# A change to a kernel

A Trainium2 kernel in Tile for eight cores. Each change is traced through the code before it is run; then its result is given, and at the end why.

## The inputs

From the reference program:

~~~python
D_MODEL = 1024
BATCH = 1
SEQ = 256
DEPTH = 2
N_MIXERS = 2
N_LAYERS_A = (DEPTH + 1) // 2
N_LAYERS_B = DEPTH // 2
A_HEADS = 16
A_HEAD_DIM = D_MODEL // A_HEADS
A_GROUPS = ((128, 1), (512, 4), (2048, 16))
A_N_GROUPS = len(A_GROUPS)
A_PAD = A_GROUPS[-1][0]
Q_BLOCK = 128
B_INNER = 2 * D_MODEL
B_HEADS = 4
B_HEAD_DIM = B_INNER // B_HEADS
B_CONV = 4
B_QKV_BLOCK = 4
B_CHUNK = 128
D_FF = 4 * D_MODEL
PLE_DIM = 256
EPS = 1e-6
NEG_INF = -1e30
kernel_name = 'hybrid_dilated_attn_mlstm_trunk'
_first_inputs = setup_float32
~~~

The reference program's inputs, by name, type and shape, before any split over the cores:

~~~text
x: bfloat16 [1, 256, 1024]
p: bfloat16 [2, 1, 256, 256]
a_norm: bfloat16 [1, 1024]
a_w_qkv: bfloat16 [1, 1024, 9216]
a_q_gain: bfloat16 [1, 3, 64]
a_k_gain: bfloat16 [1, 3, 64]
a_w_o: bfloat16 [1, 1024, 1024]
b_norm: bfloat16 [1, 1024]
b_w_up: bfloat16 [1, 1024, 4096]
b_conv_w: bfloat16 [1, 4, 2048]
b_conv_b: bfloat16 [1, 2048]
b_w_q: bfloat16 [1, 512, 4, 4]
b_w_k: bfloat16 [1, 512, 4, 4]
b_w_v: bfloat16 [1, 512, 4, 4]
b_w_gate: bfloat16 [1, 6144, 8]
b_b_gate: bfloat16 [1, 8]
b_h_gain: bfloat16 [1, 2048]
b_skip: bfloat16 [1, 2048]
b_w_down: bfloat16 [1, 2048, 1024]
mlp_norm: bfloat16 [2, 1024]
mlp_w1: bfloat16 [2, 1024, 4096]
mlp_w2: bfloat16 [2, 4096, 1024]
ple_norm: bfloat16 [2, 1024]
ple_w_gate: bfloat16 [2, 1024, 1024]
ple_w_proj: bfloat16 [2, 256, 1024]
~~~

## The kernel

This version passes the check below.

~~~python
import numpy as np
import ml_dtypes
import concourse.bass as bass
from concourse import mybir
from concourse.libnrt import PhysicalAddress
from concourse.replica_groups import get_dma_mask_from_physical, logical_to_physical_core_id
from concourse.dve_ops import TENSOR_TENSOR_REDUCE, TENSOR_TENSOR_REDUCE_ADD_MIN
ALL = ("core_a", "core_b", "hbm")
PAIR = ("core_a", "core_b")
G = [list(range(8))]
EPS = 1e-6
DUMP = None
def input_shard_spec():
    return {
        "mlp_w1": (None, None, ALL),
        "mlp_w2": (None, ALL, None),
        "b_conv_w": (None, None, PAIR),
        "b_conv_b": (None, PAIR),
        "b_h_gain": (None, ALL),
        "b_skip": (None, ALL),
        "b_w_q": (None, PAIR, None, None),
        "b_w_k": (None, PAIR, None, None),
        "b_w_v": (None, PAIR, None, None),
    }
def _consts():
    p = np.arange(128)
    def tt(b):
        return 4 * (p // 2) + 2 * b + p % 2
    BIG = 1e30
    def block(bq, bk, window, dil):
        d = tt(bq)[:, None] - tt(bk)[None, :]
        ok = (d >= 0) & (d <= window) & (d % dil == 0)
        return np.where(ok, d, BIG)
    dist = np.concatenate(
        [
            block(0, 1, 128, 1),
            block(0, 0, 128, 1),
            block(0, 0, 512, 4),
            block(0, 0, 2048, 16),
            block(1, 0, 128, 1),
        ],
        axis=1,
    )
    causal = np.where(p[None, :] >= p[:, None], 0.0, BIG)
    causal = np.concatenate([causal, np.zeros((128, 128))], axis=1)
    blk = (p[:, None] // 4 == np.arange(32)[None, :]).astype(np.float32)
    cb = np.concatenate([dist, causal, blk], axis=1).astype(ml_dtypes.bfloat16)
    cc = np.zeros((8, 128, 4), np.float32)
    for c in range(8):
        for j in range(2):
            h = 2 * c + j
            cc[c, :, j] = -8.0 * 2.0 ** (-8.0 * (h + 1) / 16)
        g = np.arange(64) % 8
        cc[c, :64, 2] = g == c // 2
        cc[c, :64, 3] = g == 4 + c // 2
    return cb, cc
def kernel(tc, ins, outs):
    E = mybir.EngineType
    with tc.tile_pool(name="sb", bufs=1) as wp, tc.tile_pool(
        name="ps", bufs=7, space=bass.MemoryType.PSUM
    ) as pp, tc.tile_pool(name="pw", bufs=1, space=bass.MemoryType.PSUM) as wpp, tc.manual_schedule(engines={E.PE, E.Activation, E.DVE, E.Pool, E.SP}):
        _body(tc, ins, outs, wp, pp, wpp)
TAGS = dict(
    qkT="t4a", h16="t4c", dw="t4c", xr="t4d", BD="t4d",
    sc00="t2a", sc01="t2b", sc10="t2c", sc11="t2d", pc2="t2a", pc3="t2b", pz="t2c", sgz="t2d",
    bias="t5", xmp="t5", qk="t6", xc="t6", vb="t2g", xo="t2g",
    Wd1="WQ", WQ="WQ", Wo="Wo", Wd0="Wo", wg0="wg", wg1="wg", w1_0="w1", w1_1="w1", w2_0="w2", w2_1="w2",
    wpj0="wpj", wpj1="wpj", pr0="pr", pr1="pr", hT0_m0="hT0", hT0_b="hT0", hT0_m1="hT0", hT1_m0="hT1", hT1_b="hT1", hT1_m1="hT1", fin0="t4b", fin1="t4a", a0="a", a1="a",
    x5="xg_m0", pps1="pps0", x5p="x2p", VA="VR", VR="VR",
    junk="jk", junk2="jk2", jk="jk", PT="jk2",
    P00="t1a", l1="t1a", P01="t1b", lf="t1b", P10="t1c", F="t1c", P11="t1d", bs="t1d",
    pts00="t1e", Nm="t1e", pts01="t1f", mt="t1f", v="t15", ar="t15",
)
def _body(tc, ins, outs, wp, pp, wpp):
    nc = tc.nc
    bf, f16, f32, f32r = mybir.dt.bfloat16, mybir.dt.float16, mybir.dt.float32, mybir.dt.float32r
    A = mybir.ActivationFunctionType
    O = mybir.AluOpType
    act, dve, pe, pool, sp = nc.scalar, nc.vector, nc.tensor, nc.gpsimd, nc.sync
    out = outs[0]
    SYNC = mybir.DependencyInfo(mybir.DependencyClass.Sync, mybir.DependencyReason.DATA)
    def dump(name, ap):
        if DUMP is not None:
            DUMP(tc, name, ap)
    cb_np, cc_np = _consts()
    cb_d = nc.inline_tensor(cb_np, name="c_b")
    cc_d = nc.inline_tensor(cc_np, name="c_c")
    def sb(name, shape, dt):
        return wp.tile(shape, dt, name=name, tag=TAGS.get(name, name))
    def bank(shape, dt=f32):
        return pp.tile(shape, dt, name="bank", tag="b")
    def load(dst, src, after=None):
        i = sp.dma_start(out=dst, in_=src)
        if after is not None:
            tc.add_manual_dep(i.ins, after.ins.name, SYNC, reason="bulk gate")
        return i
    act.preload_act_table_set("natural_log_exp_and_others")
    xr = sb("xr", [128, 2, 1024], bf)
    xv = ins["x"][0].rearrange("(u b e) d -> b u e d", b=2, e=2)
    VA = sb("VA", [1, 1024], bf)
    load(xr[:, 0, :], xv[0])
    load(VA[:], ins["a_norm"][:, :])
    load(xr[:, 1, :], xv[1])
    pid = sp.snap(sp.partition_id())
    wqkv = ins["a_w_qkv"][0].rearrange("(k p) (g w n) -> g w p k n", p=128, g=3, w=3)
    WQt = sb("WQ", [128, 9, 8, 128], bf)
    WQ = {}
    order = [(0, 0), (0, 1), (1, 0), (1, 1), (2, 0), (2, 1), (0, 2), (1, 2), (2, 2)]
    def load_wqkv(gw):
        g, w = gw
        t = WQt[:, g * 3 + w, :, :]
        load(t, wqkv[g, w][:, :, bass.ds(pid * 128, 128)])
        WQ[gw] = t
    load_wqkv(order[0])
    QG = sb("QG", [6, 64], bf)
    load(QG[0:3, :], ins["a_q_gain"][0])
    load(QG[3:6, :], ins["a_k_gain"][0])
    for gw in order[1:6]:
        load_wqkv(gw)
    cb = sb("cb", [128, 928], bf)
    load(cb[:], cb_d[:, :])
    cc = sb("cc", [128, 4], f32)
    load(cc[:], cc_d[bass.ds(pid, 1), :, :].rearrange("a p n -> (a p) n"))
    for gw in order[6:]:
        load_wqkv(gw)
    xo = sb("xo", [32, 1024], bf)
    load(xo[:], ins["x"][0][bass.ds(pid * 32, 32), :])
    VR = sb("VR", [5, 1024], bf)
    load(VR[0:2, :], ins["mlp_norm"][:, :])
    load(VR[2:4, :], ins["ple_norm"][:, :])
    load(VR[4:5, :], ins["b_norm"][:, :])
    Wo = sb("Wo", [128, 8, 1024], bf)
    wov = ins["a_w_o"][0].rearrange("(k p) n -> p k n", p=128)
    for j in range(4):
        load(Wo[:, 2 * j : 2 * j + 2, :], wov[:, 2 * j : 2 * j + 2, :])
    pr0 = sb("pr0", [32, 256], bf)
    load(pr0[:], ins["p"][0, 0][bass.ds(pid * 32, 32), :])
    dist = cb[:, 0:640]
    causal = cb[:, 640:896]
    blkm = cb[:, 896:928]
    onesb = sb("onesb", [128, 256], bf)
    pool.memset(onesb[:], 1.0)
    identb_ = sb("identb", [128, 128], bf)
    pool.affine_select(
        out=identb_[:], in_=onesb[:, 0:128], pattern=[[-1, 128]], compare_op=O.is_equal, fill=0.0, base=0, channel_multiplier=1
    )
    identb = identb_[:]
    onesf = sb("onesf", [128, 256], f32)
    pool.memset(onesf[:], 1.0)
    blk1f = sb("blk1f", [128, 128], f32)
    pool.memset(blk1f[:], 0.0)
    pool.memset(blk1f[0:64, 0:64], 1.0)
    pool.memset(blk1f[64:128, 64:128], 1.0)
    epst = sb("epst", [128, 1], f32)
    pool.memset(epst[:], EPS)
    eps64 = sb("eps64", [128, 1], f32)
    pool.memset(eps64[:], EPS / 4096)
    lneps = sb("lneps", [128, 1], f32)
    pool.memset(lneps[:], float(np.log(512 * EPS)))
    ident16 = sb("ident16", [128, 128], f16)
    pool.tensor_copy(ident16[:], identb)
    ident64 = sb("ident64", [128, 128], f16)
    pool.tensor_scalar_mul(ident64[:], identb, 64.0)
    blk1 = sb("blk1", [128, 128], f32r)
    dve.tensor_copy(blk1[:], blk1f[:])
    bias = sb("bias", [128, 2, 640], f32)
    wbank = wpp.tile([128, 256], f32, name="wbank")
    def warm(n):
        for _ in range(n):
            pe.matmul(wbank[:, 0:256], identb, onesb[:], start=True, stop=True)
    ppid = pool.snap(pool.partition_id())
    spar = pool.snap(ppid % 2)
    poth = pool.snap(256 - spar * 256)
    pown = pool.snap(spar * 256)
    CV = sb("CV", [4, 256], bf)
    HS = sb("HS", [2, 256], bf)
    junk = sb("junk", [128, 1024], bf)
    junk2 = sb("junk2", [128, 1024], bf)
    ms = sb("ms", [128, 2], f32)
    r64 = sb("r64", [128, 2], f32)
    dgx = sb("dgx", [128, 2, 128], f16)
    warm(9)
    gvp = bank([128, 8, 2], bf)
    for k in range(8):
        pe.transpose(gvp[:, k, 0:1], VA[:, k * 128 : k * 128 + 128], identb[0:1, 0:1])
    ga = sb("ga", [128, 8], f32)
    dve.tensor_scalar(ga[:], gvp[:, :, 0], 1.0 / 64, None, O.mult)
    act.activation(junk[:], xr[:, 0, :], A.Square, accum_out=ms[:, 0:1])
    dve.custom_op(
        TENSOR_TENSOR_REDUCE, out=junk2[:], in0=xr[:, 1, :], in1=xr[:, 1, :], s0=0.0, s1=1.0, accum_out=ms[:, 1:2]
    )
    xT = [bank([128, 2, 256]) for _ in range(4)]
    for b in range(2):
        act.activation(r64[:, b : b + 1], ms[:, b : b + 1], A.Ln, scale=1.0 / (1024 * 4096), bias=eps64[:])
        act.activation(r64[:, b : b + 1], r64[:, b : b + 1], A.Exp, scale=-0.5)
        act.activation(dgx[:, b, :], identb, A.Copy, scale=r64[:, b : b + 1])
        warm(2 - b)
        for k in range(8):
            pe.matmul(
                xT[k // 2][:, k % 2, b * 128 : b * 128 + 128],
                xr[:, b, k * 128 : k * 128 + 128],
                dgx[:, b, :],
                start=True,
                stop=True,
                skip_group_check=True,
            )
    h16 = sb("h16", [128, 8, 256], f16)
    KO = (0, 2, 1, 3, 4, 6, 5, 7)
    for k in KO:
        if k // 2 % 2 == 0:
            act.activation(h16[:, k, :], xT[k // 2][:, k % 2, :], A.Copy, scale=ga[:, k : k + 1])
        else:
            dve.tensor_scalar_mul(h16[:, k, :], xT[k // 2][:, k % 2, :], ga[:, k : k + 1])
    qk = sb("qk", [128, 2, 3, 256], f32r)
    qg = sb("qg", [128, 6], f32)
    PS, sqs, sqi = {}, {}, []
    def proj(i, mid):
        g, w = order[i]
        PS[i] = bank([128, 2, 256])
        for n, k in enumerate(KO):
            if n == 6:
                mid()
            pe.matmul(PS[i][:, 0, :], WQ[g, w][:, k, :], h16[:, k, :], start=(n == 0), stop=(n == 7), skip_group_check=True)
    def sq_of(i):
        sqs[i] = sb("sq%d" % (i % 2), [128, 256], f32r)
        sqi.append(act.activation(sqs[i][:], PS[i][:, 0, :], A.Square, scale=0.125))
    def ss_of(i):
        pe.matmul(PS[i][:, 1, :], blk1[:], sqs[i][:], start=True, stop=True, skip_group_check=True)
    def qk_of(i):
        g, w = order[i]
        rs = sb("rs%d" % (i % 2), [128, 256], f32)
        act.activation(rs[:], PS[i][:, 1, :], A.Ln, bias=epst[:])
        act.activation(rs[:], rs[:], A.Exp, scale=-0.5)
        dve.scalar_tensor_tensor(
            qk[:, w, g, :], PS[i][:, 0, :], qg[:, w * 3 + g : w * 3 + g + 1], rs[:], O.mult, O.mult
        )
    def gains():
        qgp = bank([128, 8], bf)
        for j in range(2):
            pe.transpose(qgp[j * 64 : j * 64 + 64, 0:6], QG[:], identb[0:6, 0:6])
        dve.tensor_copy(qg[:], qgp[:, 0:6])
    for i in range(6):
        proj(i, (lambda: ss_of(i - 1)) if i else (lambda: None))
        sq_of(i)
        if i:
            qk_of(i - 1)
        if i == 4:
            for j in range(2):
                dve.tensor_scalar_mul(bias[:, j, :], dist, cc[:, j : j + 1])
        if i == 0:
            gains()
        if i == 3:
            g_l = sqi[-1]
    og = sb("og", [128, 8, 32], f16)
    og_cm = tc.collective(replica_groups=G, shared_outs=[og[:]], sems=1)
    og_cc = og_cm.__enter__()
    first = []
    def sld(out, in_):
        i = pool.dma_start(out=out, in_=in_)
        if not first:
            tc.add_manual_dep(i.ins, g_l.ins.name, SYNC, reason="small loads gate")
            first.append(i)
    CB = sb("CB", [1, 256], bf)
    BW = sb("BW", [128, 3, 4, 4], bf)
    WG = sb("WG", [128, 3, 2, 8], bf)
    BG = sb("BG", [8, 1], bf)
    for j, n in enumerate(("b_w_q", "b_w_k", "b_w_v")):
        wv = ins[n][0].rearrange("b j k -> (b j) k")
        sld(out=BW[:, j, 0:2, :], in_=wv[bass.ds(pown, 256), :].rearrange("(c p) k -> p c k", p=128))
        sld(out=BW[:, j, 2:4, :], in_=wv[bass.ds(poth, 256), :].rearrange("(c p) k -> p c k", p=128))
    for j in range(3):
        sld(
            out=WG[:, j, :, :],
            in_=ins["b_w_gate"][0][bass.ds(ppid * 256 + 2048 * j, 256), :].rearrange("(c p) g -> p c g", p=128),
        )
    sld(out=BG[:], in_=ins["b_b_gate"].rearrange("a g -> g a"))
    sld(out=CB[:, 0:256], in_=ins["b_conv_b"][:, bass.ds(pown, 256)])
    sld(out=CV[:], in_=ins["b_conv_w"][0][:, bass.ds(pown, 256)])
    sld(out=HS[0:1, :], in_=ins["b_h_gain"][:, :])
    sld(out=HS[1:2, :], in_=ins["b_skip"][:, :])
    def bd(j, c):
        return BD[:, j, c, :, :].rearrange("p n k -> p (n k)")
    blocks = {0: [(0, 1), (0, 0), (1, 0), (2, 0)], 1: [(0, 1), (1, 1), (2, 1), (0, 0)]}
    units = [(0, 0), (1, 0), (0, 1), (1, 1)]
    S = {u: bank([128, 512]) for u in units}
    vp = bank([128, 2, 128])
    def scores(gs, us):
        for h, b in us:
            for j, (g, kb) in enumerate(blocks[b]):
                if g in gs:
                    i_ = pe.matmul(
                        S[h, b][:, j * 128 : j * 128 + 128],
                        qk[h * 64 : h * 64 + 64, 0, g, b * 128 : b * 128 + 128],
                        qk[h * 64 : h * 64 + 64, 1, g, kb * 128 : kb * 128 + 128],
                        start=True,
                        stop=True,
                    )
        return i_
    v = sb("v", [128, 2, 3, 128], f16)
    def vproj(g):
        for b in range(2):
            for k in range(8):
                d_ = vp[:, b, :] if g == 0 else vp2[:, b, g - 1, :]
                pe.matmul(d_, h16[:, k, b * 128 : b * 128 + 128], WQ[g, 2][:, k, :], start=(k == 0), stop=(k == 7))
    g_s = scores((0,), units[0:2])
    ss_of(5)
    qk_of(5)
    scores((0,), units[2:4])
    scores((1,), units)
    vproj(0)
    act.copy(v[:, :, 0, :], vp[:])
    scores((2,), units)
    vp2 = bank([128, 2, 2, 128])
    vproj(1)
    vproj(2)
    P, dgr = {}, {}
    mn = {u: sb("mn%d%d" % u, [128, 1], f32) for u in units}
    dn = {u: sb("dn%d%d" % u, [128, 1], f32) for u in units}
    rd = {u: sb("rd%d%d" % u, [128, 1], f32) for u in units}
    sc = {u: sb("sc%d%d" % u, [128, 512], f32) for u in units}
    def smax(u):
        h, b = u
        dve.custom_op(
            TENSOR_TENSOR_REDUCE_ADD_MIN,
            out=sc[u][:],
            in0=S[u][:],
            in1=bias[:, h, b * 128 : b * 128 + 512],
            s0=3.0e38,
            s1=-0.125,
            accum_out=mn[u][:],
        )
        P[u] = sb("P%d%d" % u, [128, 512], f16)
        act.activation(P[u][:], sc[u][:], A.Exp, scale=-1.0, bias=mn[u][:], accum_out=dn[u][:])
    def rdg(u, eng):
        dve.reciprocal(rd[u][:], dn[u][:])
        dgr[u] = sb("dg%d%d" % u, [128, 128], f16)
        eng.tensor_scalar_mul(dgr[u][:], ident16[:], rd[u][:])
    PTS = {}
    def ptr(u, eng):
        pt = bank([128, 512])
        for j in range(4):
            pe.matmul(pt[:, j * 128 : j * 128 + 128], P[u][:, j * 128 : j * 128 + 128], dgr[u][:], start=True, stop=True)
        PTS[u] = sb("pts%d%d" % u, [128, 512], f16)
        if eng is act:
            act.copy(PTS[u][:], pt[:])
        else:
            dve.tensor_copy(PTS[u][:], pt[:])
    oT = [bank([128, 128]) for b in range(2)]
    osb = sb("osb", [128, 256], f16)
    def pv(u):
        h, b = u
        for j, (g, kb) in enumerate(blocks[b]):
            pe.matmul(
                oT[b][h * 64 : h * 64 + 64, :],
                v[:, kb, g, h * 64 : h * 64 + 64],
                PTS[u][:, j * 128 : j * 128 + 128],
                start=(j == 0),
                stop=(j == 3),
            )
    def o_out(b):
        return dve.tensor_copy(
            osb[:].rearrange("p (u b e) -> p b u e", b=2, e=2)[:, b], oT[b][:].rearrange("p (u e) -> p u e", e=2)
        )
    smax(units[0])
    smax(units[1])
    smax(units[2])
    rdg(units[0], dve)
    smax(units[3])
    rdg(units[1], dve)
    ptr(units[0], dve)
    xsm = bank([128, 480], bf)
    xop = xsm[:, 0:256].rearrange("p (k t) -> p k t", k=8)
    for k in range(8):
        pe.transpose(xop[:, k, :], xo[:, k * 128 : k * 128 + 128], identb[0:32, 0:32])
    gvp = xsm[:, 256:304].rearrange("p (k t) -> p k t", k=8)
    for k in range(8):
        pe.transpose(gvp[:, k, 0:5], VR[:, k * 128 : k * 128 + 128], identb[0:5, 0:5])
    rdg(units[2], dve)
    act.copy(v[:, :, 1:3, :], vp2[:])
    rdg(units[3], dve)
    ptr(units[1], act)
    ptr(units[2], dve)
    pv(units[0])
    ptr(units[3], act)
    pv(units[1])
    o_out(0)
    pv(units[2])
    pv(units[3])
    g_q = o_out(1)
    x0 = sb("x0", [128, 256], bf)
    act.copy(x0[:], xop.rearrange("p k t -> p (k t)"))
    gv = sb("gv", [128, 8, 5], f32)
    act.copy(gv[:], gvp[:, :, 0:5])
    dump("osb", osb[:])
    n = og_cc.remote_dma_broadcast_einops(og[:], osb[:], remote_sem=og_cc.sems[0], rearrange="R p (S t) -> S p R t")
    og_cc.wait_inc(og_cc.sems[0], n, acquire=[og[:]])
    og_cm.__exit__(None, None, None)
    BD = sb("BD", [128, 3, 4, 32, 4], bf)
    for j in range(3):
        for c in range(4):
            dve.tensor_tensor(
                BD[:, j, c, :, :],
                BW[:, j, c, :].unsqueeze(1).broadcast_to([128, 32, 4]),
                blkm.unsqueeze(2).broadcast_to([128, 32, 4]),
                O.mult,
            )
    def bc_k(ap, n=4):
        return ap.unsqueeze(1).broadcast_to([128, n, 32])
    def v3(ap, k=4):
        return ap.rearrange("p (k t) -> p k t", k=k)
    def H(h):
        return slice(h * 128, h * 128 + 128)
    def proj32(W, rhs_of, nk, dst, h, start=True):
        W = W if isinstance(W, list) else [W]
        first = None
        for m in range(4):
            mm = 4 * h + m
            for k in range(nk):
                i = pe.matmul(
                    dst[:, m * 32 : m * 32 + 32],
                    W[k // 8][:, k % 8, mm * 128 : mm * 128 + 128],
                    rhs_of(k),
                    start=(start and k == 0),
                    stop=(k == nk - 1),
                    skip_group_check=not start,
                )
                first = first or i
        return first
    def resid(dst, parts, h):
        for n, t in enumerate(parts):
            pe.matmul(dst, identb, t[:, H(h)], start=(n == 0), stop=False, skip_group_check=True)
    def hilo(dst, src, h):
        dve.tensor_copy(dst[0][:, H(h)], src)
        return dve.tensor_tensor(dst[1][:, H(h)], src, dst[0][:, H(h)], O.subtract)
    def hl(name):
        return [sb(name + "h", [128, 256], bf), sb(name + "l", [128, 256], bf)]
    class Norm:
        def __init__(self, gi, tag, dt):
            self.gi, self.tag = gi, tag
            self.sq = sb("sq_" + tag, [128, 256], bf)
            self.xg = sb("xg_" + tag, [128, 256], dt)
        def square(self, x, h, eng=None):
            if eng is dve:
                dve.tensor_tensor(self.sq[:, H(h)], x, x, O.mult)
            else:
                act.activation(self.sq[:, H(h)], x, A.Square)
        def gained(self, x, h):
            g = gv[:, 4 * h : 4 * h + 4, self.gi].unsqueeze(2).broadcast_to([128, 4, 32])
            return dve.tensor_tensor(v3(self.xg[:, H(h)]), v3(x), g, O.mult)
        def ln(self, pad=0):
            m = bank([128, 32])
            for k in range(8):
                if k == 4:
                    warm(pad)
                pe.matmul(m[:], onesb[:, 0:128], self.sq[:, k * 32 : k * 32 + 32], start=(k == 0), stop=(k == 7))
            l = sb("ln_" + self.tag, [128, 32], f32)
            act.activation(l[:], m[:], A.Ln, scale=1.0 / 1024, bias=epst[:])
            return l
        def r(self, l, scale=-0.5):
            r = sb("r_" + self.tag, [128, 32], f32)
            act.activation(r[:], l[:], A.Exp, scale=scale)
            return r
        def h(self, r, scale):
            h = sb("h_" + self.tag, [128, 256], f16)
            for j in range(2):
                self.last = dve.scalar_tensor_tensor(
                    v3(h[:, H(j)]), v3(self.xg[:, H(j)]), scale, bc_k(r[:]), O.mult, O.mult
                )
            return h
    def gather(h, tag, dt):
        hT = [sb("hT%d_" % j + tag, [128, 8, 128], dt) for j in range(2)]
        with tc.collective(replica_groups=G, shared_outs=[hT[0][:], hT[1][:]], sems=2) as cc_:
            ns = []
            for j in range(2):
                src = h(j) if callable(h) else h[:, H(j)]
                ns.append(cc_.remote_dma_broadcast_einops(hT[j][:], src, remote_sem=cc_.sems[j], repeat="R p f -> S p R f"))
            for j in range(2):
                cc_.wait_inc(cc_.sems[j], ns[j], acquire=[hT[j][:]])
        return hT
    def tok(hT, k):
        return hT[k // 4][:, :, (k % 4) * 32 : (k % 4) * 32 + 32]
    def mlp_up(i, hT, w1, dt, mid=None):
        a = sb("a%d" % i, [128, 4, 256], dt)
        first = None
        ub = [bank([128, 256]) for f in range(4)]
        for kh in range(2):
            if kh and mid:
                mid()
            for f in range(4):
                for k in range(4 * kh, 4 * kh + 4):
                    m = pe.matmul(
                        ub[f][:].rearrange("p (r t) -> p r t", r=8),
                        w1[:, k, f * 128 : f * 128 + 128],
                        tok(hT, k),
                        start=(k == 0),
                        stop=(k == 7),
                    )
                    first = first or m
                if kh:
                    rl = sb("rl%d" % f, [128, 256], dt)
                    act.activation(rl[:], ub[f][:], A.Relu)
                    dve.tensor_tensor(a[:, f, :], rl[:], rl[:], O.mult)
        return a, first
    def mlp_down(i, a, w2, dt, mid=None):
        ys = [sb("ys%d" % q, [128, 8, 64], dt) for q in range(4)]
        yr = [sb("yr%d" % q, [128, 8, 64], dt) for q in range(4)]
        with tc.collective(replica_groups=G, shared_outs=[t[:] for t in yr], sems=4) as cc_:
            y = [bank([128, 2, 256]) for _ in range(3)]
            y3 = [bank([128, 256]) for _ in range(2)]
            def part(q, fs):
                for m in range(2):
                    for f in fs:
                        pe.matmul(
                            y[q][:, m, :] if q < 3 else y3[m][:],
                            w2[f][:, (2 * q + m) * 128 : (2 * q + m) * 128 + 128],
                            a[:, f, :],
                            start=(f == 0 and (m == 0 or q == 3)),
                            stop=(f == 3),
                            skip_group_check=True,
                        )
            part(0, (0, 1, 2))
            part(1, (0, 1, 2))
            ns = []
            for q in range(4):
                part(q, (3,) if q < 2 else range(4))
                d_ = ys[q][:].rearrange("p s (m t) -> p s m t", m=2)
                if q < 3:
                    s_ = y[q][:].rearrange("p m (s t) -> p s m t", s=8)
                    dve.tensor_copy(d_, s_) if q != 1 else act.copy(d_, s_)
                else:
                    dve.tensor_copy(d_[:, :, 0, :], y3[0][:].rearrange("p (s t) -> p s t", s=8))
                    last = act.copy(d_[:, :, 1, :], y3[1][:].rearrange("p (s t) -> p s t", s=8))
                if q == 1 and mid:
                    mid()
                ns.append(
                    cc_.remote_dma_broadcast_einops(
                        yr[q][:], ys[q][:], remote_sem=cc_.sems[q], rearrange="R p S f -> S p R f"
                    )
                )
            for q in range(4):
                cc_.wait_inc(cc_.sems[q], ns[q], acquire=[yr[q][:]])
        return yr, last
    def fold(s, yr, idm, h, start):
        first = None
        for q in range(2):
            for r in range(8):
                i = pe.matmul(
                    s[:, q * 64 : q * 64 + 64],
                    idm,
                    yr[2 * h + q][:, r, :],
                    start=(start and q + r == 0),
                    stop=(r == 7),
                    skip_group_check=True,
                )
                first = first or i
        return first
    def zproj(W, x, z, mid=None):
        for kh in range(2):
            if kh and mid:
                mid()
            for mm in range(8):
                for k in range(4 * kh, 4 * kh + 4):
                    pe.matmul(
                        z[mm // 4][:, (mm % 4) * 32 : (mm % 4) * 32 + 32],
                        W[:, k, mm * 128 : mm * 128 + 128],
                        x[:, k * 32 : k * 32 + 32],
                        start=(k == 0 and mm % 4 == 0),
                        stop=(k == 7),
                        skip_group_check=True,
                    )
    def ple_in(i, pr):
        tp = bank([128, 2, 32], bf)
        for k in range(2):
            pe.transpose(tp[:, k, :], pr[:, k * 128 : k * 128 + 128], identb[0:32, 0:32])
        pT = sb("pT%d" % i, [128, 2, 32], bf)
        dve.tensor_copy(pT[:], tp[:])
        return pT
    def ple_proj(wpj, pT):
        pj = [bank([128, 128]) for _ in range(2)]
        for h in range(2):
            proj32(wpj, lambda k: pT[:, k, :], 2, pj[h], h)
        return pj
    def load_w1(i, after):
        w1 = sb("w1_%d" % i, [128, 8, 512], bf)
        load(w1[:], ins["mlp_w1"][i].rearrange("(k p) n -> p k n", p=128), after)
        return w1
    def load_w2(i, after):
        t = sb("w2_%d" % i, [128, 4, 1024], bf)
        v_ = ins["mlp_w2"][i].rearrange("(k p) n -> p k n", p=128)
        for f in range(0, 4, 2):
            load(t[:, f : f + 2, :], v_[:, f : f + 2, :], after)
        return [t[:, f, :] for f in range(4)]
    def load_wg(i, t, js, after):
        v_ = ins["ple_w_gate"][i].rearrange("(k p) n -> p k n", p=128)
        for j in js:
            load(t[:, :, j * 256 : j * 256 + 256], v_[:, :, j * 256 : j * 256 + 256], after)
    def load_wpj(i, after):
        wpj = sb("wpj%d" % i, [128, 2, 1024], bf)
        v_ = ins["ple_w_proj"][i].rearrange("(k p) n -> p k n", p=128)
        for h in range(2):
            load(wpj[:, :, h * 512 : h * 512 + 512], v_[:, :, h * 512 : h * 512 + 512], after)
        return wpj
    w1 = sb("w1_0", [128, 8, 512], bf)
    w1v = ins["mlp_w1"][0].rearrange("(k p) n -> p k n", p=128)
    for j in range(2):
        load(w1[:, 4 * j : 4 * j + 4, :], w1v[:, 4 * j : 4 * j + 4, :], g_q)
    w2_ = sb("w2_0", [128, 4, 1024], bf)
    w2v = ins["mlp_w2"][0].rearrange("(k p) n -> p k n", p=128)
    load(w2_[:, 0, :], w2v[:, 0, :])
    w2 = [w2_[:, f, :] for f in range(4)]
    wg0 = sb("wg0", [128, 8, 1024], bf)
    yo = [bank([128, 128]) for _ in range(2)]
    x1 = hl("x1")
    nm = Norm(0, "m0", f32)
    for h in range(2):
        resid(yo[h][:], [x0], h)
    warm(2)
    for h in range(2):
        i = proj32(Wo, lambda k: og[:, k, :], 8, yo[h], h, start=False)
        if h == 0:
            g_o = i
        nm.square(yo[h][:], h)
        nm.gained(yo[h][:], h)
    warm(2)
    h1 = nm.h(nm.r(nm.ln()), 0.125)
    g_n = nm.last
    hT1 = gather(h1, "m0", f16)
    for h in range(2):
        hilo(x1, yo[h][:], h)
    xmp = sb("xmp", [128, 2, 260], f16)
    dve.memset(xmp[:], 0.0)
    bg = sb("bg", [8, 1], f32)
    dve.tensor_scalar(bg[:], BG[:], 0.125, None, O.mult)
    sel = sb("sel", [64, 128], f32)
    seli = sb("seli", [64, 128], f32r)
    dve.tensor_scalar_mul(seli[:], onesf[0:64, 0:128], cc[0:64, 2:3])
    dve.tensor_scalar_mul(sel[:], onesf[0:64, 0:128], cc[0:64, 3:4])
    csm = bank([128, 128], bf)
    cvp = csm[:, 0:24].rearrange("p (k t) -> p k t", k=4)
    for c in range(2):
        pe.transpose(cvp[:, c, 0:4], CV[:, c * 128 : c * 128 + 128], identb[0:4, 0:4])
    hsp = csm[:, 24:28].rearrange("p (k t) -> p k t", k=2)
    for c in range(2):
        pe.transpose(hsp[:, c, :], HS[:, c * 128 : c * 128 + 128], identb[0:2, 0:2])
    prp = csm[:, 64:128].rearrange("p (k t) -> p k t", k=2)
    for k in range(2):
        pe.transpose(prp[:, k, :], pr0[:, k * 128 : k * 128 + 128], identb[0:32, 0:32])
    BDT = bank([128, 8, 128], bf)
    BVT = bank([128, 2, 128], bf)
    for c in range(4):
        for j in range(2):
            pe.transpose(BDT[:, j * 4 + c, :], bd(j, c), identb)
    for c in range(2):
        pe.transpose(BVT[:, c, :], bd(2, c), identb)
    BDTs = sb("BDTs", [128, 10, 128], bf)
    act.copy(BDTs[:, 0:8, :], BDT[:])
    act.copy(BDTs[:, 8:10, :], BVT[:])
    cv = sb("cv", [128, 2, 4], f32)
    act.copy(cv[:], cvp[:, 0:2, 0:4])
    hs = sb("hs", [128, 2, 2], f32)
    act.copy(hs[:], hsp)
    pT0 = sb("pT0", [128, 2, 32], bf)
    act.copy(pT0[:], prp)
    warm(7)
    dsk = sb("dsk", [128, 2, 128], bf)
    for c in range(2):
        dve.tensor_scalar(dsk[:, c, :], identb, hs[:, c, 1:2], 0.5, O.mult, O.mult)
    dw = sb("dw", [128, 2, 4, 128], bf)
    for c in range(2):
        for j in range(4):
            dve.tensor_scalar_mul(dw[:, c, j, :], identb, cv[:, c, j : j + 1])
    Mp = bank([128, 4, 128])
    for c in range(4):
        pe.matmul(Mp[:, c, :], BDTs[:, c, :], BDTs[:, 4 + c, :], start=True, stop=True)
    Mqk = sb("Mqk", [128, 4, 128], f16)
    act.activation(Mqk[:], Mp[:], A.Copy, scale=0.25)
    gbp = bank([128, 256])
    pe.matmul(gbp[:], onesb[0:1, 0:128], HS[0:1, :], start=True, stop=True)
    GB = sb("GB", [128, 256], f32)
    act.copy(GB[:], gbp[:])
    warm(2)
    a0, g_h = mlp_up(0, hT1, w1, f16)
    load(w2_[:, 1, :], w2v[:, 1, :], g_n)
    load(w2_[:, 2:4, :], w2v[:, 2:4, :])
    load_wg(0, wg0, (0, 1, 2), None)
    w1b = sb("w1_1", [128, 8, 512], bf)
    w1v1 = ins["mlp_w1"][1].rearrange("(k p) n -> p k n", p=128)
    w1v = ins["mlp_w1"][1].rearrange("(k p) n -> p k n", p=128)
    Wd = [sb("Wd%d" % j, [128, 8, 1024], bf) for j in range(2)]
    wdv = ins["b_w_down"][0].rearrange("(k p) n -> p k n", p=128)
    def load_wd(mjs, after):
        for m, j in mjs:
            load(Wd[j][:, :, m * 256 : m * 256 + 256], wdv[:, 8 * j : 8 * j + 8, m * 256 : m * 256 + 256], after)
    yr0, g_y = mlp_down(0, a0, w2, f16)
    Wx = sb("Wx", [128, 8, 256], bf)
    Wz = sb("Wz", [128, 8, 256], bf)
    wup = ins["b_w_up"][0].rearrange("(k p) n -> p k n", p=128)
    load_wg(0, wg0, (3,), g_y)
    wpj0 = load_wpj(0, None)
    load(Wx[:], wup[:, :, bass.ds(pid * 256, 256)])
    load(Wz[:], wup[:, :, bass.ds(pid * 256 + 2048, 256)])
    load(w1b[:, 0, :], w1v[:, 0, :])
    x2p = sb("x2p", [128, 256], f32)
    nm = Norm(2, "p0", f32)
    x2b = [bank([128, 128]) for _ in range(2)]
    for h in range(2):
        resid(x2b[h][:], x1, h)
    for h in range(2):
        i = fold(x2b[h], yr0, ident64[:], h, False)
        if h == 0:
            g_f = i
        nm.square(x2b[h][:], h)
        nm.gained(x2b[h][:], h)
    warm(2)
    l = nm.ln()
    r = nm.r(l)
    act.preload_act_table_set("exp_and_others")
    h2 = nm.h(r, 1.0 / 64)
    dve.tensor_copy(x2p[:, H(0)], x2b[0][:])
    dve.tensor_copy(x2p[:, H(1)], x2b[1][:])
    x3 = sb("x3", [128, 256], f32)
    x3s = hl("x3")
    nm = Norm(4, "b", f32)
    warm(4)
    z = [bank([128, 128]) for _ in range(2)]
    th = [sb("tg%d" % h, [128, 128], f32) for h in range(2)]
    zproj(wg0, h2, z)
    pj = ple_proj(wpj0, pT0)
    for h in range(2):
        act.activation(th[h][:], z[h][:], A.Tanh, scale=32.0)
    warm(3)
    for h in range(2):
        dve.scalar_tensor_tensor(th[h][:], th[h][:], 1.0, pj[h][:], O.add, O.mult)
        dve.scalar_tensor_tensor(x3[:, H(h)], th[h][:], 0.5, x2p[:, H(h)], O.mult, O.add)
        if h == 0:
            nm.square(x3[:, H(0)], 0, dve)
    nm.gained(x3[:, H(0)], 0)
    nm.square(x3[:, H(1)], 1, dve)
    nm.gained(x3[:, H(1)], 1)
    act.preload_act_table_set("natural_log_exp_and_others")
    dump("x3", x3[:])
    h3 = nm.h(nm.r(nm.ln(3)), 1.0)
    act.preload_act_table_set("exp_and_others")
    hB = gather(h3, "b", f16)
    for h in range(2):
        g_x = hilo(x3s, x3[:, H(h)], h)
    wcp = bank([128, 2, 2, 8])
    for c in range(2):
        for j in range(2):
            pe.matmul(wcp[:, c, 0, :], BDTs[:, j * 4 + c, :], WG[:, j, c, :], start=(j == 0), stop=(j == 1))
        pe.matmul(wcp[:, c, 1, :], BDTs[:, 8 + c, :], WG[:, 2, c, :], start=True, stop=True)
    WC = sb("WC", [128, 2, 2, 8], f16)
    dve.tensor_scalar(WC[:, :, 0, :], wcp[:, :, 0, :], 0.5, None, O.mult)
    dve.tensor_copy(WC[:, :, 1, :], wcp[:, :, 1, :])
    warm(11)
    xc = sb("xc", [128, 2, 256], f16)
    th = sb("th", [128, 2, 256], f32)
    sz = sb("sz", [128, 2, 256], f32)
    xmr = sb("xmr", [128, 2, 260], f16)
    xcr = sb("xcr", [128, 2, 256], f16)
    gr = sb("gr", [64, 256], f32)
    gs = sb("gs", [8, 256], f32)
    ym = sb("qkT", [128, 4, 256], f16)
    vb = sb("vb", [128, 2, 512], bf)
    def xcv(c):
        return (xc if c < 2 else xcr)[:, c % 2, :]
    def up(W, c, dst, ks=range(8)):
        for k in ks:
            pe.matmul(
                dst.rearrange("p (r t) -> p r t", r=8),
                W[:, k, c * 128 : c * 128 + 128],
                tok(hB, k),
                start=(k == 0),
                stop=(k == 7),
            )
    def conv(c):
        p = bank([128, 256])
        for j in range(4):
            pe.matmul(p[:], dw[:, c, j, :], xmp[:, c, j : j + 256], start=(j == 0), stop=False)
        pe.matmul(p[:], CB[:, c * 128 : c * 128 + 128], onesb[0:1, :], start=False, stop=True)
        act.activation(th[:, c, :], p[:], A.Tanh, scale=0.5)
        dve.scalar_tensor_tensor(xc[:, c, :], th[:, c, :], 1.0, p[:], O.add, O.mult)
    def yproj(cs):
        p = bank([128, 2, 256])
        for c in cs:
            pe.matmul(p[:, c % 2, :], Mqk[:, c, :], xcv(c), start=True, stop=True)
        dve.tensor_copy(ym[:, cs[0] : cs[0] + 2, :], p[:])
    def values(b):
        p = bank([128, 512])
        for c in range(4):
            x_ = (xmp if c < 2 else xmr)[:, c % 2, 3 + b * 128 : 131 + b * 128]
            pe.matmul(p[:, c * 128 : c * 128 + 128], x_, bd(2, c), start=True, stop=True)
        act.copy(vb[:, b, :], p[:])
    def s_e(t, src):
        act.activation(t, src, A.Exp, scale=-1.0)
    def s_l(t):
        act.activation(t, t, A.Ln, bias=1.0)
    def to_partner(cc_, dst, src, sem, lsem):
        for arm in tc.SwitchCoreId([mybir.EngineType.Pool]):
            peer = logical_to_physical_core_id(arm.logical ^ 1, arm.node_id_4)
            pa = PhysicalAddress.from_phys(peer, node_id=arm.node_id_4)
            mask = get_dma_mask_from_physical(arm.pa.phys, peer)
            cc_.remote_dma(dst, src, remote_sem=sem, local_sem=lsem, pid=pa.pnc, routing_id=pa.rid, dma_engine_mask=mask)
        return bin(mask).count("1")
    with tc.collective(replica_groups=G, shared_outs=[xmr[:], xcr[:], gr[:]], sems=5) as cc_:
        xb = [bank([128, 256]) for _ in range(2)]
        up(Wx, 0, xb[0][:], range(0, 4))
        up(Wx, 1, xb[1][:], range(0, 4))
        for c in range(2):
            up(Wx, c, xb[c][:], range(4, 8))
        act.copy(xmp[:, 0, 3:259], xb[0][:])
        dve.tensor_copy(xmp[:, 1, 3:259], xb[1][:])
        n_m = to_partner(cc_, xmr[:], xmp[:], cc_.sems[0], cc_.sems[3])
        load_wd(((0, 0), (1, 0)), g_x)
        load(w1b[:, 1:3, :], w1v[:, 1:3, :])
        conv(0)
        conv(1)
        n_c = to_partner(cc_, xcr[:], xc[:], cc_.sems[1], cc_.sems[4])
        gp = bank([8, 256])
        for c in range(2):
            pe.matmul(gp[:], WC[:, c, 1, :], xmp[:, c, 3:259], start=(c == 0), stop=False)
        zp = [bank([128, 256])]
        up(Wz, 0, zp[0][:], range(0, 4))
        for c in range(2):
            pe.matmul(gp[:], WC[:, c, 0, :], xc[:, c, :], start=False, stop=(c == 1))
        g_g = act.activation(gs[:], gp[:], A.Identity, bias=bg[:])
        n_g = cc_.remote_dma_broadcast_einops(gr[:], gs[:], remote_sem=cc_.sems[2], repeat="R g f -> S (R g) f")
        for sem, n, t in zip(cc_.sems, (n_m, n_c, n_g), (xmr, xcr, gr)):
            cc_.wait_inc(sem, n, acquire=[t[:]])
        for sem, n, t in zip(cc_.sems[3:], (n_m, n_c), (xmp, xc)):
            cc_.wait_inc(sem, n, acquire_for_writing=[t[:]])
    load_wd(((0, 1), (1, 1), (2, 0), (2, 1)), g_g)
    w2t = sb("w2_1", [128, 4, 1024], bf)
    w2v = ins["mlp_w2"][1].rearrange("(k p) n -> p k n", p=128)
    w2b = [w2t[:, f, :] for f in range(4)]
    wg1 = sb("wg1", [128, 8, 1024], bf)
    dump("gr", gr[:])
    act.preload_act_table_set("natural_log_exp_and_others")
    up(Wz, 0, zp[0][:], range(4, 8))
    pz = sb("pz", [128, 256], f32)
    sgz = sb("sgz", [128, 2, 256], f32)
    dve.tensor_scalar(pz[:], zp[0][:], -44.0, None, O.max)
    values(0)
    values(1)
    yproj((0, 1))
    gri = sb("gri", [64, 256], f32r)
    pool.tensor_copy(gri[:], gr[:])
    gf, gi = bank([128, 256]), bank([128, 256])
    pe.matmul(gf[:], sel[:], gr[:], start=True, stop=True)
    l1 = sb("l1", [128, 256], f32)
    mf = sb("lf", [128, 256], f32)
    F = sb("F", [128, 256], f32)
    bs = sb("bs", [128, 256], f32)
    dve.tensor_scalar(l1[:], gf[:], -44.0, None, O.max)
    dve.tensor_scalar(mf[:], gf[:], 44.0, 0.0, O.add, O.min)
    s_e(l1[:], l1[:])
    s_l(l1[:])
    s_e(sgz[:, 0, :], pz[:])
    pe.matmul(gi[:], seli[:], gri[:], start=True, stop=True)
    yproj((2, 3))
    zp.append(bank([128, 256]))
    up(Wz, 1, zp[1][:])
    s_e(sgz[:, 1, :], zp[1][:])
    pool.tensor_scalar(sgz[:, 1, :], sgz[:, 1, :], 1.0e18, None, O.min)
    for c in range(2):
        s_l(sgz[:, c, :])
        s_e(sgz[:, c, :], sgz[:, c, :])
    dve.tensor_tensor_scan(F[:], mf[:], l1[:], 0.0, O.add, O.subtract)
    dve.tensor_tensor(bs[:], gi[:], F[:], O.subtract)
    Nm = sb("Nm", [128, 256], f32)
    dve.tensor_tensor_scan(Nm[:], bs[:], bs[:], -3.0e38, O.max, O.max)
    ST = bank([128, 384])
    def st(c):
        pe.matmul(
            ST[:, 0:256], xcv(c)[:, 0:128], ym[:, c, :], start=(c == 0), stop=(c == 3), skip_group_check=True
        )
        pe.matmul(
            ST[:, 256:384], xcv(c)[:, 128:256], ym[:, c, 128:256], start=False, stop=(c == 3), skip_group_check=True
        )
    for c in range(4):
        st(c)
    small = bank([128, 8])
    colp, mcp, dnp = small[:, 0:2], small[:, 2:4], small[:, 4:6]
    for b in range(2):
        pe.matmul(colp[:, b : b + 1], bs[0:1, b * 128 : b * 128 + 128], onesf[0:1, 0:1], start=True, stop=True)
    warm(3)
    cols = sb("cols", [128, 2], f32)
    act.copy(cols[:], colp)
    Nc = sb("Nc", [128, 2, 128], f32)
    ar = sb("ar", [128, 384], f32)
    for b in range(2):
        dve.tensor_tensor(Nc[:, b, :], Nm[:, b * 128 : b * 128 + 128], causal[:, 0:128], O.add)
    def dec(dst, src, b):
        return act.activation(dst, src, A.Exp, scale=-1.0, bias=cols[:, b : b + 1])
    g_d = dec(ar[:, 128:256], Nm[:, 128:256], 0)
    load_wd(((3, 0), (3, 1)), g_d)
    load(w1b[:, 3, :], w1v1[:, 3, :])
    dec(ar[:, 0:128], Nc[:, 0, :], 0)
    dec(ar[:, 256:384], Nc[:, 1, :], 1)
    mt = sb("mt", [128, 256], f32)
    pool.tensor_tensor(mt[:], F[:], Nm[:], O.add)
    pool.tensor_tensor(sz[:, 0, :], sgz[:, 0, :], pz[:], O.mult)
    for b in range(2):
        pe.matmul(mcp[:, b : b + 1], mt[0:1, b * 128 : b * 128 + 128], onesf[0:1, 0:1], start=True, stop=True)
    warm(1)
    em = sb("em", [128, 2], f32)
    PT = sb("PT", [128, 384], bf)
    dve.scalar_tensor_tensor(PT[:, 0:128], ST[:, 0:128], 512.0**-0.5, ar[:, 0:128], O.mult, O.mult)
    dve.scalar_tensor_tensor(PT[:, 128:384], ST[:, 128:384], 512.0**-0.5, ar[:, 128:384], O.mult, O.mult)
    dve.tensor_scalar(em[:], mcp, -28.0, None, O.max)
    dve.tensor_tensor(sz[:, 1, :], sgz[:, 1, :], zp[1][:], O.mult)
    act.activation(em[:], em[:], A.Exp, scale=-2.0, bias=lneps[:])
    ng = sb("ng", [128, 2, 256], bf)
    ssq = sb("ssq", [128, 2], f32)
    jk = sb("jk", [128, 512], bf)
    d2 = sb("d2", [128, 2], f32)
    srcs = {0: [(0, 0)], 1: [(128, 0), (256, 1)]}
    pn = {b: bank([128, 512]) for b in range(2)}
    def acc(dst, b, rhs):
        n_ = len(srcs[b])
        for j, (off, s) in enumerate(srcs[b]):
            pe.matmul(dst, PT[:, off : off + 128], rhs(s), start=(j == 0), stop=(j == n_ - 1))
    for b in range(2):
        acc(pn[b][:], b, lambda s: vb[:, s, :])
        acc(dnp[:, b : b + 1], b, lambda s: onesb[:, 0:1])
    obp = [bank([128, 256]) for c in range(2)]
    for c in range(2):
        pe.matmul(obp[c][:], dsk[:, c, :], xc[:, c, :], start=True, stop=False, skip_group_check=True)
    rh = sb("rh", [128, 2], f32)
    act.activation(jk[:], pn[0][:], A.Square, accum_out=ssq[:, 0:1])
    act.activation(d2[:], dnp, A.Square, scale=(512 * EPS) ** 0.5)
    act.activation(jk[:], pn[1][:], A.Square, accum_out=ssq[:, 1:2])
    dve.tensor_tensor(d2[:], d2[:], em[:], O.max)
    dve.tensor_tensor(ng[:, 0, :], pn[0][:, 0:256], GB[:], O.mult)
    dve.tensor_tensor(ssq[:], ssq[:], d2[:], O.add)
    dve.tensor_tensor(ng[:, 1, :], pn[1][:, 0:256], GB[:], O.mult)
    dgr_ = sb("dgh", [128, 2, 128], bf)
    act.activation(rh[:], ssq[:], A.Ln, scale=1.0 / 512)
    act.activation(rh[:], rh[:], A.Exp, scale=-0.5)
    dve.tensor_scalar_mul(dgr_[:, 0, :], identb, rh[:, 0:1])
    act.activation(dgr_[:, 1, :], identb, A.Copy, scale=rh[:, 1:2])
    ob = [sb("ob%d" % c, [128, 8, 32], bf) for c in range(2)]
    obr = [sb("obr%d" % c, [128, 8, 32], bf) for c in range(2)]
    for c in range(2):
        for b in range(2):
            pe.matmul(
                obp[c][:, b * 128 : b * 128 + 128], ng[:, b, c * 128 : c * 128 + 128], dgr_[:, b, :],
                start=False, stop=True, skip_group_check=True,
            )
    with tc.collective(replica_groups=G, shared_outs=[obr[0][:], obr[1][:]], sems=2) as cc_:
        ns = []
        for c in range(2):
            g_b = dve.tensor_tensor(
                ob[c][:], obp[c][:].rearrange("p (s t) -> p s t", s=8), sz[:, c, :].rearrange("p (s t) -> p s t", s=8), O.mult
            )
            ns.append(
                cc_.remote_dma_broadcast_einops(obr[c][:], ob[c][:], remote_sem=cc_.sems[c], rearrange="R p S f -> S p R f")
            )
        for c in range(2):
            cc_.wait_inc(cc_.sems[c], ns[c], acquire=[obr[c][:]])
    g_b = dve.tensor_copy(jk[:, 0:256], ob[1][:].rearrange("p s t -> p (s t)"))
    load(w1b[:, 4:8, :], w1v1[:, 4:8, :], g_b)
    load(w2t[:, 0, :], w2v[:, 0, :])
    x4 = sb("x4", [128, 256], f32)
    nm = Norm(1, "m1", bf)
    yd = [bank([128, 128]) for _ in range(2)]
    for h in range(2):
        resid(yd[h][:], x3s, h)
    warm(4)
    def x4_half(h):
        for c in range(2):
            for m in range(4):
                mm = 4 * h + m
                for r in range(8):
                    k = 2 * r + c
                    pe.matmul(
                        yd[h][:, m * 32 : m * 32 + 32],
                        Wd[k // 8][:, k % 8, mm * 128 : mm * 128 + 128],
                        obr[c][:, r, :],
                        start=False,
                        stop=(c == 1 and r == 7),
                        skip_group_check=True,
                    )
        i = nm.gained(yd[h][:], h)
        if h == 0:
            load(w2t[:, 1, :], w2v[:, 1, :], i)
        nm.square(yd[h][:], h)
        return nm.xg[:, H(h)]
    hT4 = gather(x4_half, "m1", bf)
    for h in range(2):
        i = dve.tensor_copy(x4[:, H(h)], yd[h][:])
        g_4 = i if h == 0 else g_4
    r4 = []
    a1, g_h = mlp_up(1, hT4, w1b, bf, lambda: r4.append(nm.r(nm.ln(), -1.0)))
    r4 = r4[0]
    pr1 = sb("pr1", [32, 256], bf)
    load(pr1[:], ins["p"][1, 0][bass.ds(pid * 32, 32), :], g_4)
    load(w2t[:, 2:4, :], w2v[:, 2:4, :])
    load_wg(1, wg1, (0, 1), None)
    wgv = ins["ple_w_gate"][1].rearrange("(k p) n -> p k n", p=128)
    load(wg1[:, 0:4, 512:768], wgv[:, 0:4, 512:768])
    pT1 = []
    yr1, g_y = mlp_down(1, a1, w2b, bf, lambda: pT1.append(ple_in(1, pr1)))
    load(wg1[:, 0:4, 768:1024], wgv[:, 0:4, 768:1024], g_y)
    load(wg1[:, 4:8, 512:1024], wgv[:, 4:8, 512:1024])
    wpj1 = load_wpj(1, None)
    x5 = sb("x5", [128, 256], f32)
    nm = Norm(3, "p1", bf)
    t5 = sb("t5", [128, 256], f32)
    for h in range(2):
        f_ = bank([128, 128])
        i = fold(f_, yr1, identb, h, True)
        if h == 0:
            pass
        dve.tensor_tensor(v3(t5[:, H(h)]), v3(f_[:]), bc_k(r4[:]), O.mult)
        dve.tensor_tensor(x5[:, H(h)], t5[:, H(h)], x4[:, H(h)], O.add)
        nm.square(x5[:, H(h)], h)
        nm.gained(x5[:, H(h)], h)
    dump("x5", x5[:])
    x6b = sb("x6b", [128, 2, 2, 2, 32], bf)
    z = [bank([128, 128]) for _ in range(2)]
    r5 = []
    def norm5():
        r5.append(nm.r(nm.ln()))
        act.preload_act_table_set("exp_and_others")
    zproj(wg1, nm.xg, z, norm5)
    r5 = r5[0]
    pj = ple_proj(wpj1, pT1[0])
    os_ = [sb("os%d" % h, [64, 256], bf) for h in range(2)]
    fin = [sb("fin%d" % h, [64, 8, 256], bf) for h in range(2)]
    zs = [sb("tg%d" % h, [128, 128], f32) for h in range(2)]
    for h in range(2):
        dve.tensor_tensor(v3(zs[h][:]), v3(z[h][:]), bc_k(r5[:]), O.mult)
        act.activation(zs[h][:], zs[h][:], A.Tanh, scale=0.5)
    with tc.collective(replica_groups=G, shared_outs=[fin[0][:], fin[1][:]], sems=4) as cc_:
        ns = []
        for h in range(2):
            dve.scalar_tensor_tensor(zs[h][:], zs[h][:], 1.0, pj[h][:], O.add, O.mult)
            z_ = zs[h][:].rearrange("p (q j t) -> p j q t", q=2, j=2)
            x_ = x5[:, H(h)].rearrange("p (q j t) -> p j q t", q=2, j=2)
            for j in range(2):
                dve.scalar_tensor_tensor(x6b[:, h, j], z_[:, j], 0.5, x_[:, j], O.mult, O.add)
            op = bank([64, 2, 128], bf)
            for j in range(2):
                pe.transpose(op[:, j, :], x6b[:, h, j].rearrange("p q t -> p (q t)"), identb)
            act.copy(os_[h][:], op[:].rearrange("p j d -> p (j d)"))
            for q in range(2):
                ns.append(
                    cc_.remote_dma_broadcast_einops(
                        fin[h][q * 32 : q * 32 + 32],
                        os_[h][q * 32 : q * 32 + 32],
                        remote_sem=cc_.sems[2 * h + q],
                        repeat="R p f -> S p R f",
                    )
                )
        for h in range(2):
            for q in range(2):
                cc_.wait_inc(cc_.sems[2 * h + q], ns[2 * h + q], acquire=[fin[h][q * 32 : q * 32 + 32]])
    for h in range(2):
        for q in range(2):
            c0 = h * 512 + q * 256
            o_ = out[0, :, c0 : c0 + 256].rearrange("(r t) c -> t r c", r=8)
            sp.dma_start(out=o_, in_=fin[h][q * 32 : q * 32 + 32])
~~~

## The check

Each version is built for the chip and then run in the instruction-level simulator with its race detector on. The run must end, and the outputs must be finite and agree with the reference within bounds. A version can fail by a data race, a semaphore race, a deadlock, NaN or inf, wrong values, a read of memory that it has not written, or a refusal by the build. The simulator fills memory that was never written with NaN and refuses most reads of bytes that still belong to an earlier tile. Tile gives a tile its slot at its first write; tiles of one tag take their slots in the order in which the code first writes them, while other ready work may be reordered; a deadlock over slots is found when the kernel is built.

## Change 1, to the kernel above

~~~diff
--- before.py
+++ after.py
@@ -699,7 +699,7 @@
     wpj0 = load_wpj(0, None)
     load(Wx[:], wup[:, :, bass.ds(pid * 256, 256)])
     load(Wz[:], wup[:, :, bass.ds(pid * 256 + 2048, 256)])
-    load(w1b[:, 0, :], w1v[:, 0, :])
+    load(w1b[:, 0:3, :], w1v1[:, 0:3, :])
     x2p = sb("x2p", [128, 256], f32)
     nm = Norm(2, "p0", f32)
     x2b = [bank([128, 128]) for _ in range(2)]
@@ -812,7 +812,7 @@
         dve.tensor_copy(xmp[:, 1, 3:259], xb[1][:])
         n_m = to_partner(cc_, xmr[:], xmp[:], cc_.sems[0], cc_.sems[3])
         load_wd(((0, 0), (1, 0)), g_x)
-        load(w1b[:, 1:3, :], w1v[:, 1:3, :])
+        load(w1b[:, 3:5, :], w1v1[:, 3:5, :])
         conv(0)
         conv(1)
         n_c = to_partner(cc_, xcr[:], xc[:], cc_.sems[1], cc_.sems[4])
@@ -894,7 +894,7 @@
         return act.activation(dst, src, A.Exp, scale=-1.0, bias=cols[:, b : b + 1])
     g_d = dec(ar[:, 128:256], Nm[:, 128:256], 0)
     load_wd(((3, 0), (3, 1)), g_d)
-    load(w1b[:, 3, :], w1v1[:, 3, :])
+    load(w1b[:, 5:7, :], w1v1[:, 5:7, :])
     dec(ar[:, 0:128], Nc[:, 0, :], 0)
     dec(ar[:, 256:384], Nc[:, 1, :], 1)
     mt = sb("mt", [128, 256], f32)
@@ -958,9 +958,8 @@
             )
         for c in range(2):
             cc_.wait_inc(cc_.sems[c], ns[c], acquire=[obr[c][:]])
-    g_b = dve.tensor_copy(jk[:, 0:256], ob[1][:].rearrange("p s t -> p (s t)"))
-    load(w1b[:, 4:8, :], w1v1[:, 4:8, :], g_b)
-    load(w2t[:, 0, :], w2v[:, 0, :])
+    load(w2t[:, 0:2, :], w2v[:, 0:2, :], g_b)
+    load(w2t[:, 2, :], w2v[:, 2, :])
     x4 = sb("x4", [128, 256], f32)
     nm = Norm(1, "m1", bf)
     yd = [bank([128, 128]) for _ in range(2)]
@@ -983,7 +982,7 @@
                     )
         i = nm.gained(yd[h][:], h)
         if h == 0:
-            load(w2t[:, 1, :], w2v[:, 1, :], i)
+            load(w2t[:, 3, :], w2v[:, 3, :], i)
         nm.square(yd[h][:], h)
         return nm.xg[:, H(h)]
     hT4 = gather(x4_half, "m1", bf)
@@ -994,15 +993,14 @@
     a1, g_h = mlp_up(1, hT4, w1b, bf, lambda: r4.append(nm.r(nm.ln(), -1.0)))
     r4 = r4[0]
     pr1 = sb("pr1", [32, 256], bf)
-    load(pr1[:], ins["p"][1, 0][bass.ds(pid * 32, 32), :], g_4)
-    load(w2t[:, 2:4, :], w2v[:, 2:4, :])
-    load_wg(1, wg1, (0, 1), None)
+    load(w1b[:, 7, :], w1v1[:, 7, :], g_4)
+    load(pr1[:], ins["p"][1, 0][bass.ds(pid * 32, 32), :])
+    load_wg(1, wg1, (0, 1, 2), None)
     wgv = ins["ple_w_gate"][1].rearrange("(k p) n -> p k n", p=128)
-    load(wg1[:, 0:4, 512:768], wgv[:, 0:4, 512:768])
+    load(wg1[:, 0:2, 768:1024], wgv[:, 0:2, 768:1024])
     pT1 = []
     yr1, g_y = mlp_down(1, a1, w2b, bf, lambda: pT1.append(ple_in(1, pr1)))
-    load(wg1[:, 0:4, 768:1024], wgv[:, 0:4, 768:1024], g_y)
-    load(wg1[:, 4:8, 512:1024], wgv[:, 4:8, 512:1024])
+    load(wg1[:, 2:8, 768:1024], wgv[:, 2:8, 768:1024], g_y)
     wpj1 = load_wpj(1, None)
     x5 = sb("x5", [128, 256], f32)
     nm = Norm(3, "p1", bf)
~~~

### Trace

1. The hunks in order.
 - Hunk 1, after `load(Wz[:], ...)`: the first `w1b` load grows from slice 0 to slices 0:3, and its source view is renamed from `w1v` to `w1v1`.
 - Hunk 2, in the Wx/conv collective: the load of slices 1:3 becomes 3:5, again from `w1v1`.
 - Hunk 3, after `g_d`: slice 3 becomes slices 5:7.
 - Hunk 4, after the `obr` collective: the DVE copy into `jk` is removed, and with it the rebinding of `g_b`. The load of `w1b[:, 4:8, :]` is removed. `w2t` slices 0:2 (gated by `g_b`) and 2 are loaded here.
 - Hunk 5, in `x4_half`: the `w2t` load takes slice 3 in place of 1.
 - Hunk 6, after `mlp_up(1, ...)`: a load of `w1b[:, 7, :]` gated by `g_4` is added, `pr1` loses its gate, and the `w2t[:, 2:4, :]` load goes. `wg1` is split differently: column blocks 0, 1, 2 whole, then 768:1024 for k 0:2, and after `mlp_down` k 2:8.
 Tags touched: w1, w2, wg, pr, jk. No PSUM bank or collective semaphore index changes.

2. Names and shapes in hunk 1. Is `w1v1` bound before its first use? `w1v1 = ins["mlp_w1"][1].rearrange("(k p) n -> p k n", p=128)` stands just after the `w1b` tile, ahead of `yr0, g_y = mlp_down(0, ...)`, so it precedes hunk 1. `w1v` is rebound on the next line to the same expression, so the source data do not change. Per core, `mlp_w1` has 4096/8 = 512 columns and 1024 rows, so the view is [128, 8, 512]. Slice 0:3 is [128, 3, 512] on both sides. The shapes agree.

3. Slot takeover for tag "w1". `w1_0` and `w1_1` share one slot of 8 × 512 × 2 = 8192 bytes per partition. Can the larger first load of `w1_1` overwrite weights still in use? The readers of `w1_0` are the matmuls of `a0, g_h = mlp_up(0, hT1, w1, f16)`, traced earlier, and the pool makes the new tile wait for the release of the old one. The first write to `w1_1` was already at this place. Only its extent grows, so the takeover is unchanged.

4. Coverage of `w1b` by the reader. The reader is `a1, g_h = mlp_up(1, hT4, w1b, bf, lambda: ...)`. Its loops are kh = 0, 1; f = 0..3; k from 4·kh to 4·kh+3, with the operand `w1[:, k, f * 128 : f * 128 + 128]`.
 - First trip: kh=0, f=0, k=0 reads slice 0, loaded in hunk 1.
 - Middle trips: k=3 reads slice 3, written by the 3:5 load in hunk 2. With kh=1, k=4 also comes from that load, and k=5 and k=6 come from the 5:7 load in hunk 3.
 - k=7, f=0: slice 7, bytes 7168 to 8191 of the slot. Which load wrote it before this line? The loads traced up to here are 0:3, 3:5 and 5:7, whose union is 0..6. The old `load(w1b[:, 4:8, :], ...)`, which covered it, is deleted.

5. Where slice 7 is written. The only writer is `load(w1b[:, 7, :], w1v1[:, 7, :], g_4)`. It stands after `a1, g_h = mlp_up(1, ...)`, whose Python body has already emitted all 32 matmuls. Could the dependency tracking still place the load ahead of the k=7 matmul? Dependencies are derived from the access history as instructions are traced. A read traced first and a write traced second give a write-after-read edge, which holds the DMA behind the matmul. Nothing makes the matmul wait for the load. The gate `g_4` adds a wait to the DMA only. So four matmuls (f = 0..3, k = 7) read slice 7 before its load on every schedule.

6. What those bytes hold. In the same slot, `w1_0` was filled by `load(w1[:, 4 * j : 4 * j + 4, :], ...)`, with j=1 covering slices 4 to 7. So 7168..8191 carry layer-0 weights, now under a slot owned by `w1_1`, which has not written them. The simulator refuses most reads of bytes that still belong to an earlier tile. The stale values would be finite, so wrong numbers would follow only if the read were allowed.

7. `w2t` coverage. Loads 0:2, 2 and 3 all come before `mlp_down(1, a1, w2b, ...)`: hunk 4 writes 0, 1, 2, and hunk 5 writes 3 when h == 0 inside `x4_half`, which `gather` calls with j=0. `part(0, (0, 1, 2))` and the later f=3 parts therefore read written bytes. The old readers of tag "w2" sit in `mlp_down(0)`. Closed by those three load lines.

8. `g_b` and `jk`. With the copy removed, what does `g_b` name at the gate? It is the last `g_b = dve.tensor_tensor(ob[c][:], ...)`, from c = 1, so the name is bound, and it is a DVE instruction issued before the SP load. `jk` is written by the two Square activations and the removed copy only, and nothing printed reads it afterwards, so apart from the gate no later wait depended on that write.

9. `wg1` and `pr1`. For `wg1`, columns 0:768 come from `load_wg(1, wg1, (0, 1, 2), None)`; columns 768:1024 get k 0:2, then `load(wg1[:, 2:8, 768:1024], ..., g_y)`. All 8 × 1024 is written before `zproj(wg1, nm.xg, z, norm5)`. `pr1` is loaded before the `ple_in(1, pr1)` call inside `mlp_down`; its slot's earlier tile `pr0` was last read by the `prp` transposes long before. Both are complete.

10. Could the SP queue jam before the bad read? The new load waits on `g_4`, the h=0 copy of `yd` into `x4`, and on the k=7 matmuls. The matmuls wait on `hT4` and the earlier slices, whose loads are ahead on SP. `hT4` needs `x4_half`, whose inputs `obr` and `Wd` do not depend on slice 7. `w2t[:, 3, :]` is gated by the `nm.gained` instruction for h=0, which is independent too. There is no cycle, so the k=7 read is reached.

11. Weighing. The coverage gap of step 5 is certain and schedule-independent, and it is met first at f=0, k=7 of layer 1's up-projection. The other hunks close. The forecast is that the simulator refuses the read of slice 7, which `w1_1` has not written and which still carries `w1_0`'s data. Wrong values are the remote alternative, should the bytes be let through.

Verdict before the run: it reads memory that it has not written, or goes out of bounds (chance of passing: 2 in 100).

### Result

The version read memory that it had not written, or went out of bounds.

~~~text
concourse.bass_interp.WorkerFailure: Worker process crashed during simulation: 1 (exit code 1), 4 (exit code 1), 5 (exit code 1), 6 (exit code 1), 7 (exit code 1), 8 (exit code 1)
Worker 1 raised RuntimeError: Attempt to read data for sbuf tensor w1_1_796 (id: 117) accessed memory that's potentially conflicting with
- w1_0_560 (line 89, id: 88)
(The other workers' errors are in this exception's `raised`, and on stderr.)
~~~

## Trying a fix

Step 5 found it, and step 6 the stale bytes: `w1_1_796` is `w1b`, `w1_0_560` the layer-0 tile of the same slot. Slice 7 must be written ahead of `mlp_up(1, ...)`; moving its load there keeps the change's split and its gate `g_4`.

~~~diff
--- before.py
+++ after.py
@@ -991,8 +991,8 @@
         g_4 = i if h == 0 else g_4
     r4 = []
+    load(w1b[:, 7, :], w1v1[:, 7, :], g_4)
     a1, g_h = mlp_up(1, hT4, w1b, bf, lambda: r4.append(nm.r(nm.ln(), -1.0)))
     r4 = r4[0]
     pr1 = sb("pr1", [32, 256], bf)
-    load(w1b[:, 7, :], w1v1[:, 7, :], g_4)
     load(pr1[:], ins["p"][1, 0][bass.ds(pid * 32, 32), :])
     load_wg(1, wg1, (0, 1, 2), None)
~~~

The loads 0:3, 3:5, 5:7 and 7 now cover all eight slices before the first layer-1 matmul is traced, so the k=7 matmuls wait for the last load. That load waits only for the h=0 copy of `yd`, which needs nothing from `mlp_up(1, ...)`, so no cycle forms. No tile or byte is added. The remaining risk is a fault in the redistributed `w2t` or `wg1` loads that the crash hid; their ranges are complete. Chance of passing: 94 in 100.

The patched version passed the check.

The run confirms that tracing the load first clears the refusal and that the check finds no second fault behind it; the patched version was not run on a chip. The patch cures the fault and drops no part of the change, but the k = 7 matmuls now wait for a late load. "That load waits only for the h=0 copy" is too narrow: it also stands behind the gated `w2t[:, 3, :]` load on SP. Widening 5:7 to 5:8 was another place.

## Why change 1 failed

The check's text gives the deciding rule: most reads of bytes that still belong to an earlier tile are refused. Before the change, `load(w1b[:, 4:8, :], w1v1[:, 4:8, :], g_b)`, traced ahead of `mlp_up(1, ...)`, protected these lines. A chip would be harmed too (not run): by the code's order the matmuls would use layer-0 weights in slice 7 and give finite wrong values without an error.

The trace in hindsight. The forecast was right. Step 4 decided it, by adding the three loads to 0..6 against a read of k = 0 to 7; step 5 closed the way out by trace order, and step 6 named the earlier tile. These three steps hold. The result settles that the read is reached, as step 10 argued, and that the checker refuses it before any value is compared. The patched version keeps the `w2t`, `wg1` and `pr1` lines and passed, which agrees with steps 7 and 9, though no run tested those hunks alone.

To carry over. When a change redistributes the piecewise loads of one weight tile, take each read of the tile in code order and see that the loads traced before it cover the slice it reads; a piece whose load is traced only after its own first reader is a write behind the read. A piece loaded after the first consumer is still in time if its own readers come later.
